# Copies of the gated products of FFN pairs 1 to 3 written to DRAM scratch inside the up-projection loop

A Trainium2 kernel in Tile, reviewed for correctness before it was run.

## The reference

~~~python
import math
import jax, jax.numpy as jnp
from jax import lax
import numpy as np
D_MODEL = 1024
BATCH = 1
SEQ = 512
DEPTH = 1
N_MIXERS = 2
N_ATTN_LAYERS = (DEPTH + N_MIXERS - 1) // N_MIXERS
N_SSM_LAYERS = DEPTH // N_MIXERS
ATTN_HEAD_DIM = 64
ATTN_HEADS = D_MODEL // ATTN_HEAD_DIM
Q_BLOCK = 128
SSM_EXPAND = 2
SSM_D_INNER = SSM_EXPAND * D_MODEL
SSM_HEAD_DIM = 64
SSM_HEADS = SSM_D_INNER // SSM_HEAD_DIM
SSM_GROUPS = 8
SSM_STATE = 128
SSM_CONV = 4
SSM_CHUNK = 128
SSM_XBC = SSM_D_INNER + 2 * SSM_GROUPS * SSM_STATE
FFN_DIM = 2816
FFN_CONV = 3
PLE_DIM = 256
LN_EPS = 1e-5
RMS_EPS = 1e-5
DEEPNORM_ALPHA = (2 * DEPTH) ** 0.25
DEEPNORM_BETA = (8 * DEPTH) ** -0.25
kernel_name = "fox_ssd_interleaved_deepnorm_trunk"
def layer_norm(x, g, b):
    xf = x.astype(jnp.float32)
    mu = jnp.mean(xf, axis=-1, keepdims=True)
    var = jnp.mean(jnp.square(xf - mu), axis=-1, keepdims=True)
    return ((xf - mu) * lax.rsqrt(var + LN_EPS) * g + b).astype(x.dtype)
def causal_dwconv(u, w, b):
    K = w.shape[0]
    S = u.shape[1]
    up = jnp.pad(u, ((0, 0), (K - 1, 0), (0, 0)))
    out = b
    for k in range(K):
        out = out + up[:, k:k + S] * w[k]
    return out
def fox_mixer(x, w_in, b_f, w_out):
    Bsz, S, _ = x.shape
    H, Dh = ATTN_HEADS, ATTN_HEAD_DIM
    proj = x @ w_in
    q, k, v, f_logit = jnp.split(proj, [D_MODEL, 2 * D_MODEL, 3 * D_MODEL], axis=-1)
    q = q.reshape(Bsz, S, H, Dh).transpose(0, 2, 1, 3)
    k = k.reshape(Bsz, S, H, Dh).transpose(0, 2, 1, 3)
    v = v.reshape(Bsz, S, H, Dh).transpose(0, 2, 1, 3)
    log_f = jax.nn.log_sigmoid(f_logit.astype(jnp.float32) + b_f)
    c = jnp.cumsum(log_f, axis=1).transpose(0, 2, 1)
    nb = S // Q_BLOCK
    qb = q.reshape(Bsz, H, nb, Q_BLOCK, Dh).transpose(2, 0, 1, 3, 4)
    cqb = c.reshape(Bsz, H, nb, Q_BLOCK).transpose(2, 0, 1, 3)
    kpos = jnp.arange(S)
    scale = 1.0 / math.sqrt(Dh)
    def block(args):
        qi, cqi, bi = args
        s = jnp.einsum('bhqd,bhkd->bhqk', qi, k).astype(jnp.float32) * scale
        s = s + cqi[..., None] - c[:, :, None, :]
        qpos = bi * Q_BLOCK + jnp.arange(Q_BLOCK)
        s = jnp.where(kpos[None, :] <= qpos[:, None], s, -jnp.inf)
        pr = jax.nn.softmax(s, axis=-1)
        return jnp.einsum('bhqk,bhkd->bhqd', pr.astype(v.dtype), v)
    o = lax.map(block, (qb, cqb, jnp.arange(nb)))
    o = o.transpose(1, 0, 3, 2, 4).reshape(Bsz, S, D_MODEL)
    return o @ w_out
def ssd_scan(xh, dt, A, Bm, Cm):
    Bsz, S = xh.shape[0], xh.shape[1]
    G, R, P, N, Q = SSM_GROUPS, SSM_HEADS // SSM_GROUPS, SSM_HEAD_DIM, SSM_STATE, SSM_CHUNK
    nc = S // Q
    def to_chunks(t):
        return jnp.moveaxis(t.reshape((Bsz, nc, Q) + t.shape[2:]), 1, 0)
    xc = to_chunks(xh.reshape(Bsz, S, G, R, P))
    dtc = to_chunks(dt.reshape(Bsz, S, G, R))
    Bc = to_chunks(Bm)
    Cc = to_chunks(Cm)
    A_g = A.reshape(G, R)
    tri = jnp.tril(jnp.ones((Q, Q), dtype=bool))[None, :, :, None, None]
    def step(state, inp):
        x_, dt_, B_, C_ = inp
        acum = jnp.cumsum(dt_ * A_g, axis=1)
        seg = acum[:, :, None] - acum[:, None, :]
        L = jnp.exp(jnp.where(tri, seg, -jnp.inf))
        CB = jnp.einsum('btgn,bsgn->btsg', C_, B_)
        y_intra = jnp.einsum('btsg,btsgr,bsgr,bsgrp->btgrp', CB, L, dt_, x_)
        y_inter = jnp.einsum('btgn,bgrpn,btgr->btgrp', C_, state, jnp.exp(acum))
        w_end = jnp.exp(acum[:, -1:] - acum) * dt_
        new_state = state * jnp.exp(acum[:, -1])[..., None, None] + \
            jnp.einsum('bsgn,bsgr,bsgrp->bgrpn', B_, w_end, x_)
        return new_state, (y_intra + y_inter).astype(jnp.float32)
    state0 = jnp.zeros((Bsz, G, R, P, N), jnp.float32)
    _, y = lax.scan(step, state0, (xc, dtc, Bc, Cc))
    return jnp.moveaxis(y, 0, 1).reshape(Bsz, S, SSM_HEADS, P)
def ssd_mixer(x, w_in, conv_w, conv_b, dt_bias, A_log, D_skip, norm_w, w_out):
    Bsz, S, _ = x.shape
    GN = SSM_GROUPS * SSM_STATE
    proj = x @ w_in
    z, xBC, dt_raw = jnp.split(proj, [SSM_D_INNER, SSM_D_INNER + SSM_XBC], axis=-1)
    xBC = jax.nn.silu(causal_dwconv(xBC, conv_w, conv_b))
    xs, Bm, Cm = jnp.split(xBC, [SSM_D_INNER, SSM_D_INNER + GN], axis=-1)
    dt = jax.nn.softplus(dt_raw.astype(jnp.float32) + dt_bias)
    A = -jnp.exp(A_log.astype(jnp.float32))
    xh = xs.reshape(Bsz, S, SSM_HEADS, SSM_HEAD_DIM)
    y = ssd_scan(xh, dt, A,
                 Bm.reshape(Bsz, S, SSM_GROUPS, SSM_STATE),
                 Cm.reshape(Bsz, S, SSM_GROUPS, SSM_STATE))
    y = y + D_skip[:, None] * xh
    y = y.reshape(Bsz, S, SSM_D_INNER) * jax.nn.silu(z.astype(jnp.float32))
    yg = y.reshape(Bsz, S, SSM_GROUPS, SSM_D_INNER // SSM_GROUPS)
    yg = yg * lax.rsqrt(jnp.mean(jnp.square(yg), axis=-1, keepdims=True) + RMS_EPS)
    y = yg.reshape(Bsz, S, SSM_D_INNER) * norm_w
    return y.astype(x.dtype) @ w_out
def conv_ffn(x, w_up, conv_w, conv_b, w_down):
    u, g = jnp.split(x @ w_up, [FFN_DIM], axis=-1)
    g = causal_dwconv(g, conv_w, conv_b)
    return (jax.nn.gelu(g, approximate=False) * u) @ w_down
def setup_inputs(seed: int = 0) -> dict:
    key = jax.random.key(seed)
    ks = iter(jax.random.split(key, 40))
    def nrm(shape, scale):
        return jax.random.normal(next(ks), shape, jnp.float32) * scale
    D, H = D_MODEL, ATTN_HEADS
    NA, NB = N_ATTN_LAYERS, N_SSM_LAYERS
    beta = DEEPNORM_BETA
    x = nrm((BATCH, SEQ, D), 1.0)
    p = nrm((DEPTH, BATCH, SEQ, PLE_DIM), 1.0)
    attn_w_in = nrm((NA, D, 3 * D + H), D ** -0.5)
    attn_w_in = attn_w_in.at[:, :, 2 * D:3 * D].multiply(beta)
    attn_b_f = jax.random.uniform(next(ks), (NA, H), jnp.float32, 1.0, 6.0)
    attn_w_out = nrm((NA, D, D), beta * D ** -0.5)
    ssm_in_dim = 2 * SSM_D_INNER + 2 * SSM_GROUPS * SSM_STATE + SSM_HEADS
    ssm_w_in = nrm((NB, D, ssm_in_dim), D ** -0.5)
    ssm_conv_w = nrm((NB, SSM_CONV, SSM_XBC), SSM_CONV ** -0.5)
    ssm_conv_b = nrm((NB, SSM_XBC), 0.02)
    dt0 = jnp.exp(jax.random.uniform(next(ks), (NB, SSM_HEADS), jnp.float32,
                                     math.log(1e-3), math.log(1e-1)))
    ssm_dt_bias = dt0 + jnp.log(-jnp.expm1(-dt0))
    ssm_A_log = jnp.log(jax.random.uniform(next(ks), (NB, SSM_HEADS), jnp.float32, 1.0, 16.0))
    ssm_D = 1.0 + nrm((NB, SSM_HEADS), 0.1)
    ssm_norm_w = 1.0 + nrm((NB, SSM_D_INNER), 0.05)
    ssm_w_out = nrm((NB, SSM_D_INNER, D), beta * SSM_D_INNER ** -0.5)
    ln_mix_g = 1.0 + nrm((DEPTH, D), 0.05)
    ln_mix_b = nrm((DEPTH, D), 0.02)
    ffn_w_up = nrm((DEPTH, D, 2 * FFN_DIM), D ** -0.5)
    ffn_conv_w = nrm((DEPTH, FFN_CONV, FFN_DIM), FFN_CONV ** -0.5)
    ffn_conv_b = nrm((DEPTH, FFN_DIM), 0.02)
    ffn_w_down = nrm((DEPTH, FFN_DIM, D), beta * FFN_DIM ** -0.5)
    ln_ffn_g = 1.0 + nrm((DEPTH, D), 0.05)
    ln_ffn_b = nrm((DEPTH, D), 0.02)
    ple_w_proj = nrm((DEPTH, PLE_DIM, D), beta * PLE_DIM ** -0.5)
    ple_w_gate = nrm((DEPTH, D, D), D ** -0.5)
    ple_b_gate = nrm((DEPTH, D), 0.02)
    return {"x": x, "p": p,
            "attn_w_in": attn_w_in, "attn_b_f": attn_b_f, "attn_w_out": attn_w_out,
            "ssm_w_in": ssm_w_in, "ssm_conv_w": ssm_conv_w, "ssm_conv_b": ssm_conv_b,
            "ssm_dt_bias": ssm_dt_bias, "ssm_A_log": ssm_A_log, "ssm_D": ssm_D,
            "ssm_norm_w": ssm_norm_w, "ssm_w_out": ssm_w_out,
            "ln_mix_g": ln_mix_g, "ln_mix_b": ln_mix_b,
            "ffn_w_up": ffn_w_up, "ffn_conv_w": ffn_conv_w, "ffn_conv_b": ffn_conv_b,
            "ffn_w_down": ffn_w_down, "ln_ffn_g": ln_ffn_g, "ln_ffn_b": ln_ffn_b,
            "ple_w_proj": ple_w_proj, "ple_w_gate": ple_w_gate, "ple_b_gate": ple_b_gate}
def reference(x, p, attn_w_in, attn_b_f, attn_w_out, ssm_w_in, ssm_conv_w, ssm_conv_b,
              ssm_dt_bias, ssm_A_log, ssm_D, ssm_norm_w, ssm_w_out, ln_mix_g, ln_mix_b,
              ffn_w_up, ffn_conv_w, ffn_conv_b, ffn_w_down, ln_ffn_g, ln_ffn_b,
              ple_w_proj, ple_w_gate, ple_b_gate):
    for i in range(DEPTH):
        j = i // N_MIXERS
        if i % N_MIXERS == 0:
            mix = fox_mixer(x, attn_w_in[j], attn_b_f[j], attn_w_out[j])
        else:
            mix = ssd_mixer(x, ssm_w_in[j], ssm_conv_w[j], ssm_conv_b[j], ssm_dt_bias[j],
                            ssm_A_log[j], ssm_D[j], ssm_norm_w[j], ssm_w_out[j])
        x = layer_norm(DEEPNORM_ALPHA * x + mix, ln_mix_g[i], ln_mix_b[i])
        ffn = conv_ffn(x, ffn_w_up[i], ffn_conv_w[i], ffn_conv_b[i], ffn_w_down[i])
        x = layer_norm(DEEPNORM_ALPHA * x + ffn, ln_ffn_g[i], ln_ffn_b[i])
        gate = jax.nn.sigmoid(x @ ple_w_gate[i] + ple_b_gate[i])
        x = x + gate * (p[i] @ ple_w_proj[i])
    return x
_drawn_inputs = setup_inputs
def setup_inputs(seed=0):
    import zlib
    import numpy as np
    out = dict(_drawn_inputs(seed))
    spreads = {}
    factors = {'ln_mix_b': 2.848, 'ffn_conv_b': 8.0, 'ln_ffn_b': 3.073, 'ple_b_gate': 24.513}
    for name, (base, spread) in spreads.items():
        noise = np.random.default_rng([zlib.crc32(name.encode()), seed]).standard_normal(out[name].shape)
        drawn = base * np.exp(spread * noise) if base else spread * noise
        out[name] = __import__('jax').numpy.asarray(drawn.astype(out[name].dtype))
    for name, factor in factors.items():
        out[name] = (out[name] * factor).astype(out[name].dtype)
    return out
~~~

## The kernel before

This version passed the check below.

Parts that the change does not touch are left out, as marked.

~~~python
import itertools
import math
from contextlib import ExitStack
import concourse.bass as bass
import concourse.tile as tile
from concourse import mybir
from concourse._compat import with_exitstack
F32 = mybir.dt.float32
F32R = mybir.dt.float32r
BF16 = mybir.dt.bfloat16
AF = mybir.ActivationFunctionType
ALU = mybir.AluOpType
AX = mybir.AxisListType.X
P = 128
S = 512
D = 1024
H = 16
DH = 64
F = 2816
PLE = 256
NT = S // P
KD = D // P
NF = F // P
PAIRS = (range(0, 3), range(3, 6), range(6, 9))
REST = range(18, 22)
CHUNKS = (None,) + ((1,) * 8 + (0, 1, 2, 1),) * 2 + ((1, 1, 2, 1, 2, 2, 2, 1),)
UP_PAIRS = (1, 3, 4, 5, 6, 7, 8, 9)
KEPT = (1, 3, 4, 5, 6)
IN_DRAM = (7, 8)
BESIDE = {2: (0, 2, 3), 3: (0, 2, 3), 4: (0, 2, 3), 5: (0, 2), 6: (0, 2, 3), 7: (0, 2), 8: (0, 2, 3),
          9: (0, 2, 3), 10: (0, 2)}
DMA_PAIRS = (1, 2)
APART = (1, 3, 4, 5, 6, 7, 8, 9)
HALF = S // 2
ALPHA = 2.0 ** 0.25
EPS = 1e-5
SCALE = 1.0 / math.sqrt(DH)
NEG = -1.0e30
BIG = 3.0e38
UNIT = 1024
WARM = 14
V_HEADS = ((0, 7), (7, 5), (12, 4))
OUT_FIRST = {14: (0, 1), 15: (2, 3), 16: (4,), 17: (5, 6)}
RAW_BUFS = 4
COPIES = (2, 3)
COPIES_LATE = (5, 7, 9, 11)
BANKS = ("six", "six", "two", "six", "six", "six", "two", "six")
SPLIT_BUFS = 5
PT = ((0, 896, 512), (128, 512, 384), (256, 256, 256), (256, 0, 256))
PT_N = 1408
class Weights:
# ... lines 52 to 59 left out
    def load_to(self, i):
        while self.loaded < min(i, len(self.units)):
# ... lines 62 to 64 left out
            else:
                t = self.pool.tile([P, UNIT], F32, tag="raw", name=f"raw{self.loaded}", bufs=RAW_BUFS)
            c = 0
            for part, w, *queue in src if isinstance(src, list) else [(src, n)]:
                v = t[:, c:c + w]
                if len(part.shape) == 3:
                    v = v.rearrange("p (a b) -> p a b", b=part.shape[-1])
                (queue[0] if queue else self.nc.sync).dma_start(v, part)
                c += w
            if make is not None:
# ... lines 75 to 77 left out
    def make(self, i):
        if i < len(self.units) and i not in self.pieces and self.units[i][3] is not None:
            self.load_to(i + 1)
            self.pieces[i] = self.units[i][3](self.raw[i])
    def cut_to(self, i):
        while self.cut < min(i, len(self.units)):
# ... lines 84 to 92 left out
            else:
                hi, lo = [self.pool.tile([P, UNIT], F32R, tag=g, name=f"{g}{self.cut}", bufs=SPLIT_BUFS)
# ... lines 95 to 115 left out
def trunk_layer(ctx: ExitStack, tc: tile.TileContext, xT, x2d, pT, w0, wqk, wv1, wv2, bf, wo, wup, cwb,
                wdn, wpl, wg, bg, gm, bm, gf, bff, out):
    nc = tc.nc
    def three(ps, whi, wlo, xhi, xlo, start, stop, weights_move=False, lo_first=False, on=False):
        pairs = ((wlo, xhi), (whi, xlo), (whi, xhi)) if lo_first else ((whi, xhi), (whi, xlo), (wlo, xhi))
        for n, (w, x) in enumerate(pairs):
            lhsT, rhs = (x, w) if weights_move else (w, x)
            nc.tensor.matmul(ps, lhsT, rhs, start=start and n == 0, stop=stop and n == 2,
                             skip_group_check=on)
    base = ctx.enter_context(tc.tile_pool(name="base", bufs=1))
    psum = ctx.enter_context(tc.tile_pool(name="psum", bufs=6, space=bass.MemoryType.PSUM))
    turns = itertools.cycle(BANKS)
    def bank(name, tag=None):
        tag = tag or next(turns)
        return psum.tile([P, 512], F32, tag=tag, name=name, bufs={"six": 6, "two": 2}[tag])
    def half_rows(w, k0, n, cols):
        return w[k0 * P:(k0 + n) * P, cols * 512:(cols + 1) * 512].rearrange("(k p) c -> p k c", p=P)
    W = Weights(tc, base)
# ... lines 134 to 143 left out
    VF = V_HEADS[0][1] * DH + H
# ... lines 145 to 154 left out
    def t12(b11, i, op=nc.vector.tensor_sub):
        def make(t):
            if t is None:
                to = side(i)
                if len(b11.shape) == 3:
                    to = to.rearrange("p (a b) -> p a b", b=P)
                nc.sync.dma_start(to, b11)
                return None
            t1, t2 = t[:, :512], side(i)
# ... lines 164 to 195 left out
    def up_units(j):
# ... lines 197 to 202 left out
        def unit(f, q, make=None):
            return W.add(wup[f, 1 - q], inner=P, make=make, by_dma=make is None and j in DMA_PAIRS)
        add = nc.vector.tensor_add
        return (lambda q: unit(f0, q), lambda q: unit(f1, q, t12(wup[f0, 1 - q][:, :4], 3 + q, add)),
                lambda q: unit(f1, q, up_t3),
                lambda q: W.add([(wup[f0, 1 - i][:, 4:], 512) for i in range(2)], make=t4(3, op=add)))
    dram = ctx.enter_context(tc.tile_pool(name="dram", bufs=1, space=bass.MemoryType.DRAM))
    kept = {(j, q): dram.tile([P, 4, 512], F32, name=f"kept{j}_{q}")
            for j in KEPT + IN_DRAM for q in range(2)}
    gq = {f"t{n}": dram.tile([P, 4, 512], F32, name=f"gt{n}") for n in range(1, 5)}
# ... lines 213 to 223 left out
    def up_copies():
        for j in IN_DRAM:
            for q in range(2):
                for n in range(2):
                    queue = nc.sync if j == IN_DRAM[0] else nc.gpsimd
                    queue.dma_start(kept[j, q][:, 2 * n:2 * n + 2, :].rearrange("p a (k b) -> p (a k) b", b=P),
                                    wup[2 * j + n, 1 - q])
# ... lines 231 to 253 left out
    for part in range(4):
        fs = range(6 * part, min(6 * part + 6, NF))
        todo = down_units(part - 1) if part else []
        for i in range(2 * len(fs)):
# ... lines 258 to 265 left out
            for _ in range(CHUNKS[part][i] if part else 0):
                if todo:
# ... lines 268 to 270 left out
                    else:
                        src, c, make = more
                        u_dn[part - 1].append((W.add(src, n=c, inner=512, make=make), 0))
            if j in UP_PAIRS and n == 3:
                u_up[j, 3, 0] = u_up[j, 3, 1] = stages[3](0)
        assert not todo
# ... lines 277 to 300 left out
    zeros = base.tile([P, P], F32, name="zeros")
# ... lines 302 to 307 left out
    ones = base.tile([P, P], F32, name="ones")
    nc.vector.memset(ones, 1.0)
    ident = base.tile([P, P], F32, name="ident")
    nc.gpsimd.affine_select(ident, ones, pattern=[[1, P]], base=0, channel_multiplier=-1,
                            compare_op=ALU.is_equal, fill=0.0)
    small = base.tile([P, 96], F32, name="neghalf")
    neghalf = small[:, :1]
    nc.vector.memset(neghalf, -0.5)
    xh = base.tile([P, KD, S], F32R, tag="xh", name="xh")
    xl = base.tile([P, KD, S], F32R, tag="xl", name="xl")
    edge = ctx.enter_context(tc.tile_pool(name="edge", bufs=1, side="right"))
    edge.tile([P, 120], F32, name="edge")
    oT = ExitStack()
    opool = oT.enter_context(tc.tile_pool(name="opool", bufs=1, side="right"))
    oh = opool.tile([P, KD, S], F32R, name="oh")
    ol = opool.tile([P, KD, S], F32R, name="ol")
    att = ExitStack()
    ap = att.enter_context(tc.tile_pool(name="attn", bufs=2, side="right"))
    V = ap.tile([P, NT, H, 2, DH], F32R, name="V", bufs=1)
    mask = ap.tile([P, S], F32, name="mask", bufs=1)
# ... lines 328 to 330 left out
    bf_sb = ap.tile([H, 128], F32, name="bf_sb", bufs=1)[:, :1]
    xraw = {}
    def load_x(k):
        xraw[k] = ap.tile([P, S], F32, tag=("KA", "QA")[k % 2], name=f"xraw{k}")
        if k:
            nc.sync.dma_start(xraw[k], xT[k * P:(k + 1) * P, :])
    def cut_x(k, c=slice(0, S)):
        if k == 1 or c.stop == HALF:
            nc.vector.tensor_copy(xh[:, k, c], xraw[k][:, c])
        else:
            nc.scalar.activation(xh[:, k, c], xraw[k][:, c], AF.Copy)
        return nc.vector.tensor_sub(xl[:, k, c], xraw[k][:, c], xh[:, k, c].bitcast(F32)).ins
    load_x(0)
    nc.sync.dma_start(xraw[0][:, :HALF], xT[:P, :HALF])
    W.load_to(2)
    nc.sync.dma_start(xraw[0][:, HALF:], xT[:P, HALF:])
    load_x(1)
    W.load_to(3)
    load_x(2)
    W.load_to(4)
    load_x(3)
    nc.sync.dma_start(bf_sb, bf)
    cut_x(0, slice(0, HALF))
    W.cut_to(2)
    cut_first = cut_x(0, slice(HALF, S))
    logits = {}
    fl_all = ap.tile([P, 128], F32, name="f", bufs=1)
    proj, last_v = {}, []
    def value_rows(n, amid=None):
# ... lines 360 to 365 left out
        for k in range(KD):
# ... lines 367 to 381 left out
            def first_pair(qh, ql, c0, b):
                for s in range(2):
                    a = slice(c0 + s * P, c0 + (s + 1) * P)
                    three(proj[0, s][:, b], qh[:, a], ql[:, a], xh[:, k, b], xl[:, k, b],
                          k == 0 and b.start == 0, k in (0, KD - 1), lo_first=k > 0,
                          on=k > 0 or b.start > 0)
            if n == 0 and k == 0:
                qh, ql = W.parts[u_0[0]]
                for i in range(2):
                    first_pair(qh, ql, 0, slice(i * HALF, (i + 1) * HALF))
                    some((2 * i, 2 * i + 1))
            else:
# ... lines 394 to 396 left out
                some((1, 2, 3))
            if n == 0 and k == 0:
                with tc.issue_after(cut_first):
                    cut_x(1)
            if amid is not None and k == KD // 2:
                amid()
        for t in range(NT):
# ... lines 404 to 411 left out
    KB = [ap.tile([P, S], F32R, name=f"KB{i}", bufs=1) for i in range(2)]
    QB = [ap.tile([P, S], F32R, name=f"QB{i}", bufs=1) for i in range(2)]
    PTh = [ap.tile([P, PT_N], F32R, name=f"PTh{i}", bufs=1) for i in range(2)]
    PTl = [ap.tile([P, PT_N], F32R, name=f"PTl{i}", bufs=1) for i in range(2)]
# ... lines 416 to 422 left out
    def keep_load(queue=nc.sync):
# ... lines 424 to 427 left out
        if to_keep:
            (j, q), to = to_keep.pop(0)
            ab = (ap.tile([P, UNIT], F32, name=f"ka{j}_{q}", tag="keep", bufs=1),
                  base.tile([P, UNIT], F32, name=f"kb{j}_{q}", tag="raw", bufs=RAW_BUFS))
            for n, t in enumerate(ab):
                nc.sync.dma_start(t.rearrange("p (a b) -> p a b", b=P), wup[2 * j + n, 1 - q])
            in_work.append((to, ab))
    def keep_sums(first=last_mask):
# ... lines 436 to 456 left out
    def stack(h):
# ... lines 458 to 460 left out
        QA = ap.tile([P, S], F32R, tag="QA", name=f"QA{h}")
        KA = ap.tile([P, S], F32R, tag="KA", name=f"KA{h}")
        qb, kb = QB[h % 2], KB[h % 2]
        nc.sync.dma_start(kb[64:66, :].bitcast(F32), cr[h:h + 1, 2:4, :].bitcast(F32))
        nc.sync.dma_start(qb[66:68, :].bitcast(F32), cr[h:h + 1, 0:2, :].bitcast(F32))
        nc.scalar.activation(QA[a], pq, AF.Copy, scale=SCALE)
        nc.scalar.activation(KA[a], pk, AF.Copy)
        if j:
            nc.sync.dma_start(QA[b].bitcast(F32), QA[a].bitcast(F32))
            nc.sync.dma_start(kb[0:64].bitcast(F32), KA[a].bitcast(F32))
        else:
            nc.scalar.activation(QA[b], pq, AF.Copy, scale=SCALE)
# ... lines 473 to 477 left out
    def scores(h):
        QA, KA, qb, kb = stacks.pop(h)
        pr = ap.tile([P, 10 * P], F32, tag="pr", name=f"pr{h}")
        nm = ap.tile([P, NT], F32, tag="nm", name=f"nm{h}")
        ls = ap.tile([P, NT], F32, tag="ls", name=f"ls{h}")
# ... lines 483 to 492 left out
        for i in range(NT):
            w = (i + 1) * P
            ps = tiles[i][0]
            behind = ExitStack()
            if h % 2 and last_sum:
                behind.enter_context(tc.issue_after(last_sum[0]))
            last_mask[:] = [nc.vector.tensor_tensor_reduce(
# ... lines 500 to 505 left out
        rl = ap.tile([P, NT], F32, tag="rl", name=f"rl{h}")
# ... lines 507 to 528 left out
    def values(h):
# ... lines 530 to 532 left out
        for j in range(NT):
            q0, o, w = PT[j]
            for n, p in enumerate((th, tl)):
                nc.tensor.matmul(ps[:, q0:], V[:, j, h], p[:, o:o + w], start=j == 0 and n == 0,
                                 stop=j == NT - 1 and n == 1)
        a = slice(j2 * 64, j2 * 64 + 64)
        if j2 == 0:
            outs[m] = ap.tile([P, S], F32, tag="o", name=f"o_{m}", bufs=1)
# ... lines 541 to 558 left out
    cr = ap.tile([H, 4, S], F32R, name="cr", bufs=1)
    fa = ap.tile([H, S], F32, tag="KA", name="fa")
    fb = ap.tile([H, S], F32, tag="QA", name="fb")
# ... lines 562 to 570 left out
    fz = ap.tile([H, S], F32, tag="KA", name="fz")
    nc.vector.memset(fz, 0.0)
    fc = ap.tile([H, S], F32, tag="QA", name="fc")
# ... lines 574 to 588 left out
    for h in range(H + 2):
# ... lines 590 to 592 left out
        if h < H:
# ... lines 594 to 597 left out
            if h in COPIES_LATE:
                with tc.issue_after(last_scale[0]):
                    next(copies)
            if s == 0 and h != 2:
                keep_sums()
                keep_load()
        elif s == 0:
            keep_sums()
            keep_load()
        if m + 1 < KD and h != 2:
            project(m + 1, s)
        for k in OUT_FIRST.get(h, ()):
            out_first(k)
        if s == 1 and h + 1 < H:
            stack(h + 1)
        if 1 <= h < H + 1:
            turn(h - 1)
        if h >= 2:
            values(h - 2)
        if s == 1 and h + 1 < H:
            stack(h + 2)
        if h == H:
            y = base.tile([P, NT, D], F32, tag="xh", name="y")
            for t in range(NT):
                nc.sync.dma_start(y[:, t, :], x2d[t * P:(t + 1) * P, :])
    ap.tile([P, 80], F32, name="pad", bufs=1)
    att.close()
    post = ctx.enter_context(tc.tile_pool(name="post", bufs=1))
    def row(t, src):
        nc.sync.dma_start(t, src[0:1, :].to_broadcast([P, D]))
        return t
    cw = post.tile([P, 128], F32, name="cw")[:, :NF * 4].rearrange("p (f c) -> p f c", c=4)
    nc.sync.dma_start(cw, cwb)
    stats = {}
    def add_half(t, n, ps, first):
# ... lines 633 to 637 left out
    def half_stats(t, n):
        if n == 0:
            stats[t] = post.tile([P, 2, 6], F32, tag="st", name=f"st{t}", bufs=NT)
        nc.vector.bn_stats(stats[t][:, n, :], y[:, t, n * 512:(n + 1) * 512])
    def norm(t, g, b, meanwhile=None):
        mv = post.tile([P, 4], F32, tag="mv", name="mv", bufs=2)
# ... lines 644 to 664 left out
    x1h = post.tile([P, KD, S], F32R, tag="xh", name="x1h")
    x1l = post.tile([P, KD, S], F32R, tag="xl", name="x1l")
    post.tile([P, 48], F32, name="lead")
    spool = ctx.enter_context(tc.tile_pool(name="spool", bufs=1))
    def cut_tiles(kind, n, bufs, name, dtype=F32R, pool=spool):
        return [pool.tile([P, n, HALF], dtype, tag=f"{kind}{g}", name=f"{name}{g}", bufs=bufs) for g in "hl"]
# ... lines 671 to 676 left out
    rpool = rows.enter_context(tc.tile_pool(name="rows", bufs=1))
    g1, b1 = [row(rpool.tile([P, D], F32, name=n), src) for n, src in (("g1", gm), ("b1", bm))]
# ... lines 679 to 686 left out
    for t in range(NT):
        ps = bank(f"ap{t}")
        tk = slice(t * P, (t + 1) * P)
        for k in range(KD):
            hi, lo = W.get(u_o[1][k // 2])
            c = slice(k % 2 * 512, k % 2 * 512 + 512)
            three(ps, hi[:, c], lo[:, c], oh[:, k, tk], ol[:, k, tk], k == 0, k == KD - 1,
                  weights_move=True)
            if t > 1 and k == 3:
                flip(t - 2, x1h, x1l, xt)
        add_half(t, 1, ps, True)
# ... lines 698 to 704 left out
    aside.append(base.tile([P, 8, 512], F32, tag="xl", name="side"))
    hpool = ctx.enter_context(tc.tile_pool(name="hpool", bufs=1, side="right"))
    ups = {}
    def up(f, s, c=slice(0, S), amid=None):
# ... lines 709 to 711 left out
        for k in range(KD):
            w = slice(k * P, (k + 1) * P)
            three(ups[f, s][:, c], hi[:, w], lo[:, w], x1h[:, k, c], x1l[:, k, c], k == 0, k == KD - 1)
            if amid is not None and k == 3:
                flip(*amid)
    def conv(f):
        pg = ups.pop((f, 0))
        a = gates[f] = hpool.tile([P, S], F32, tag="a", name=f"a{f}", bufs=2)
# ... lines 720 to 734 left out
            return sums[n][:, :, i * P:(i + 1) * P]
        for i in range(2):
            nc.vector.tensor_sub(s(0, i), blk(2 + i, 1), blk(2 + i, 0))
            nc.vector.scalar_tensor_tensor(s(1, i), s(0, i), -1.0, blk(i, 0), op0=ALU.mult, op1=ALU.subtract)
            nc.vector.tensor_sub(s(2, i), blk(i, 0), blk(2 + i, 0))
            nc.vector.scalar_tensor_tensor(s(3, i), blk(i, 1), -1.0, s(1, i), op0=ALU.mult, op1=ALU.subtract)
        for n in range(4):
            k = slice(4 * n, 4 * n + 4)
            nc.scalar.activation(xs[0][:, k, :], sums[n], AF.Copy)
            nc.vector.tensor_sub(xs[1][:, k, :], sums[n], xs[0][:, k, :].bitcast(F32))
    def up_step(j, st, s, E, amid=None):
        if st == 0:
            ups[j, s] = bank(f"{'gu'[s]}{2 * j}", "two" if j > 2 else None)
        ps = ups[j, s]
        z, x = ps[:, :HALF], ps[:, HALF:]
        hi, lo = W.get(u_up[j, st, s], 4)
        first, second = slice(0, HALF), slice(HALF, S)
        def go(to, col, on, a=None, sn=None):
            for k in range(4):
                w = slice((4 * col + k) * P, (4 * col + k + 1) * P)
                if a is None:
                    mh, ml = [v[:, 4 * sn + k, :] for v in xs]
                else:
                    mh, ml = [v[:, a[0] + k, a[1]] for v in (x1h, x1l)]
                three(to, hi[:, w], lo[:, w], mh, ml, k == 0 and not on, k == 3, on=on)
        e = E[:, (1 - s) * 2 * S:(2 - s) * 2 * S]
        c1 = side(7)[:, s * HALF:(s + 1) * HALF]
        if st == 0:
            go(z, 1, False, a=(4, first))
            go(x, 0, True, a=(0, first))
            nc.scalar.activation(c1, z, AF.Copy)
            nc.scalar.activation(z.rearrange("p (a b) -> p a b", b=P),
                                 zeros.unsqueeze(1).to_broadcast([P, 2, P]), AF.Copy)
            if amid is not None:
                amid()
            nc.vector.tensor_add(c1 if j in APART else e[:, :HALF], x, c1)
        elif st == 1:
            go(z, 0, True, sn=0)
            go(x, 1, True, sn=1)
            nc.scalar.activation(e[:, S:S + HALF], x, AF.Copy, scale=-1.0)
            nc.scalar.activation(e[:, S + HALF:], z, AF.Copy, scale=-1.0)
            if j in APART:
                nc.scalar.activation(e[:, :HALF], c1, AF.Copy)
        elif st == 2:
            go(z, 1, True, sn=3)
            go(x, 0, True, sn=2)
            nc.vector.tensor_sub(e[:, S:], e[:, S:], ps)
        else:
            go(x, s, True, a=(4, second))
            del ups[j, s]
            nc.scalar.activation(e[:, HALF:S], x, AF.Copy)
    def conv_of(f, E):
        c = slice(f % 2 * S, f % 2 * S + S)
        ups[f, 0], ups[f, 1] = E[:, 2 * S:][:, c], E[:, c]
        conv(f)
    def product_of(f, E):
        product(f, E[:, f % 2 * S:f % 2 * S + S])
    def operand_sums(E):
        def e(n):
            return E[:, n * HALF:(n + 1) * HALF]
        a21, a11, a22, a12, s1, s2, s3, s4 = [e(n) for n in range(8)]
        nc.vector.tensor_add(s1, a21, a22)
        nc.vector.tensor_sub(s2, s1, a11)
        nc.vector.tensor_sub(s3, a11, a21)
        nc.vector.tensor_sub(s4, a12, s2)
    def operand_parts(ops, E):
        e3 = E.rearrange("p (a b) -> p a b", b=HALF)
        for (h, l), src in zip(ops, (e3[:, 1:4:2, :], e3[:, 2:3, :], e3[:, 4:, :])):
            nc.scalar.activation(h, src, AF.Copy)
            nc.vector.tensor_sub(l, src, h.bitcast(F32))
    def down(part, ops):
        k = len(PAIRS[part])
        ua, ub, uc, ud = [list(enumerate(u_dn[part][n * k:(n + 1) * k])) for n in range(4)]
        A11, A12, A22, S1, S2, S3, S4 = (0, 0), (0, 1), (1, 0), (2, 0), (2, 1), (2, 2), (2, 3)
        acc = {(b, i): bank(f"{b}{part}{i}", "six") for b in "yzx" for i in range(2)}
        seen, opened = set(), set()
        def chain(b, a, us, col, n):
            j, (u, c0) = us[n]
            last = n == k - 1
            hi, lo = W.get(u, 3 if last and us is ua and part == 2 else 4)
            c = slice(c0 + col * 512, c0 + col * 512 + 512)
            xh, xl = ops[j][a[0]]
            for i in range(2):
                tk = slice(i * P, (i + 1) * P)
                on = (b, i) in opened
                three(acc[b, i], hi[:, c], lo[:, c], xh[:, a[1], tk], xl[:, a[1], tk], n == 0 and not on,
                      last, weights_move=True, on=on)
                if last:
                    opened.add((b, i))
        def give(b, half, n):
            for i in range(2):
                t = 2 * (1 - half) + i
                add_half(t, n, acc[b, i], part == 0 and (t, n) not in seen)
                seen.add((t, n))
        phases = ((ua, (("x", A11, 0), ("y", A12, 1)), (("x", 0, 0), ("y", 0, 0))),
                  (ub, (("z", S1, 0), ("x", S2, 1)), (("x", 0, 1), ("z", 1, 1))),
                  (uc, (("x", S3, 0), ("z", S4, 1)), (("x", 1, 1), ("z", 0, 1))),
                  (ud, (("x", A22, 0),), (("x", 1, 0),)))
        for us, products, done in phases:
            for n in range(k):
                for b, a, col in products:
                    chain(b, a, us, col, n)
                if n == k - 1:
                    for b, half, c in done:
                        give(b, half, c)
                yield
    before = None
    pending = []
    beside = sums_beside()
    next(beside)
    ordered = ExitStack()
    for part in range(4):
        ops = []
        slots = iter(CHUNKS[part] or ())
        def between():
            if next(place) in BESIDE.get(j, ()):
                beside.send(None)
            for _ in range(next(slots, 0)):
                next(before)
        def cut_rest(E, n, w, d=1):
            e, h, l = [v[:, n:w:d, :] for v in (E.rearrange("p (a b) -> p a b", b=HALF), *ops[-1])]
            first = nc.scalar.activation(h, e, AF.Copy).ins
            nc.vector.tensor_sub(l, e, h.bitcast(F32))
            return first
        for f in range(6 * part, min(6 * part + 6, NF)):
            q, j = f % 2, f // 2
            if q == 0:
                place = itertools.count()
            if f == 2:
                ordered.enter_context(tc.manual_schedule(
                    engines={mybir.EngineType.DVE, mybir.EngineType.Activation}))
            if q == 0 and j not in APART and part < 3:
                E = hpool.tile([P, 8 * HALF], F32, tag="E", name=f"E{j}")
            if f == 0:
                a, b = slice(0, HALF), slice(HALF, S)
                up(0, 0, a)
                up(0, 1, a)
                up(1, 0, a, (3, x1h, x1l, xt))
                up(0, 0, b)
                up(0, 1, b)
                up(1, 0, b)
                conv(0)
                product(0, E[:, :S])
                continue
            if j in UP_PAIRS:
                if q == 0:
                    up_step(j, 0, 0, E)
                    between()
                    up_step(j, 0, 1, E, (lambda: operand_sums(E)) if j in APART[:-1] else None)
                    if j == APART[-1]:
                        operand_sums(E)
                    if j in APART:
                        operand_parts(pending.pop(), E)
                        E = hpool.tile([P, 8 * HALF], F32, tag="E", name=f"E{j}")
                    between()
                    continue
                for st in (1, 2):
                    up_step(j, st, 0, E)
                    up_step(j, st, 1, E)
                    if st == 1:
                        between()
                between()
                conv_of(f, E)
                up_step(j, 3, 0, E)
                product_of(f, E)
                up_step(j, 3, 1, E)
                conv_of(f - 1, E)
                product_of(f - 1, E)
            else:
                if f > 1:
                    up(f, 0)
                n = 4 * (j - 3 * part) + 2 * q
                late = part and any(sum(CHUNKS[part][:n], i) % 3 == 2 for i in range(CHUNKS[part][n]))
                if not late:
                    conv(f)
                between()
                if f == 20:
                    cut_rest(E, 0, 4)
                    E = hpool.tile([P, 8 * HALF], F32, tag="E", name=f"E{j}")
                if late:
                    conv(f)
                up(f, 1)
                product(f, E[:, q * S:(q + 1) * S])
            if f == 1:
                x_sums()
            if q:
                if part < 3:
                    ops.append([cut_tiles("A", 2, 3, f"a{j}"), cut_tiles("B", 1, 5, f"b{j}", pool=hpool),
                                cut_tiles("S", 4, 4, f"s{j}")])
                    if j + 1 in APART:
                        pending.append(ops[-1])
                    else:
                        operand_sums(E)
                        operand_parts(ops[-1], E)
                else:
                    if j == APART[-1]:
                        ops.append(cut_tiles("S", 4, 4, f"s{j}"))
                        continue
                    ops.append(cut_tiles("S", 4, 4, f"s{j}"))
                    for n in (1, 0):
                        last_cut[:] = [cut_rest(E, n, 4, 2)]
            if j not in UP_PAIRS:
                between()
        if part < 3:
            before = down(part, ops)
    ordered.close()
    gb = hpool.tile([P, 2, D], F32, tag="E", name="g2b2")
    g2, b2 = row(gb[:, 0, :], gf), row(gb[:, 1, :], bff)
    x2h = post.tile([P, KD, S], F32R, tag="xh", name="x2h")
    x2l = post.tile([P, KD, S], F32R, tag="xl", name="x2l")
    for t in cut_tiles("X", 16, 1, "more", pool=hpool):
        extra.append(t.rearrange("p (a b) c -> p a (b c)", b=UNIT // HALF))
    firsts, seconds = tiles[:2], tiles[2:]
    x2t = {t: v.rearrange("p a (b c) -> p (a b) c", c=P)
           for t, v in zip(firsts, cut_tiles("S", 4, 4, "x2t", F32))}
    bgs, s12 = [v.rearrange("p a b -> p (a b)") for v in cut_tiles("S", 4, 4, "bgs", F32)]
    row(bgs, bg)
    for i, t in enumerate(tiles):
        tk = slice(t * P, (t + 1) * P)
        for n in range(2):
            ps = bank(f"r{t}_{n}", "six")
            for k in range(len(REST)):
                hi, lo = W.get(u_r[n][k // 2])
                c = slice(k % 2 * 512, k % 2 * 512 + 512)
                three(ps, hi[:, c], lo[:, c], *[v[:, 2 * (k % 2) + t // 2, t % 2 * P:t % 2 * P + P]
                                              for v in ops[k // 2]], k == 0, k == len(REST) - 1,
                      weights_move=True)
            add_half(t, n, ps, False)
            beside.send(y[:, t, n * 512:n * 512 + 1])
            half_stats(t, n)
        norm(t, g2, b2)
        if i == 0:
            W.cut_to(u_pl[1] + 1)
        if i > 1:
            flip(tiles[i - 2], x2h, x2l, x2t)
        if i == 2:
            W.cut_to(u_g["b11"][0] + 1)
    pl = base.tile([P, NT, D], F32, tag="xl", name="pl")
    b12 = pl[:, tz, 0:512]
    nc.vector.tensor_add(b12, bgs[:, 0:512], bgs[:, 512:1024])
    def embed(ps, up, ul, p0, pw, lo_c=0, w=512):
        ph, plo = W.parts[up]
        hi, lo = W.get(ul)
        for k in range(2):
            c = slice(k * 512 + lo_c, k * 512 + lo_c + w)
            pk = slice(k * pw + p0, k * pw + p0 + P)
            three(ps, hi[:, c], lo[:, c], ph[:, pk], plo[:, pk], k == 0, k == 1, weights_move=True)
    def embedding(n, t, seed=None):
        ps = bank(f"pl{t}_{n}", "six")
        embed(ps, u_p, u_pl[n], t * P, S)
        nc.scalar.activation(pl[:, t, n * 512:(n + 1) * 512], ps, AF.Copy)
        if seed is not None:
            nc.scalar.activation(ps, seed, AF.Copy)
        return ps
    whole = cut_tiles("A", 2, 3, "w21", F32)
    sg = []
    def second(i):
        t = seconds[i]
        tk = slice(t * P, (t + 1) * P)
        pa, pb = [bank("nt", "two") for _ in range(2)]
        for n, ps in enumerate((pa, pb)):
            for k in range(4):
                nc.tensor.transpose(ps[:, k * P:(k + 1) * P], y[:, t, (4 * n + k) * P:(4 * n + k + 1) * P], ident)
        a21 = whole[i].rearrange("p a b -> p (a b)")
        nc.scalar.activation(a21, pa, AF.Copy)
        pb3 = pb.rearrange("p (k c) -> p k c", c=P)
        nc.scalar.activation(x2h[:, 4:, tk], pb3, AF.Copy)
        a11, a12 = [x2t[firsts[i]][:, 4 * n:4 * n + 4, :].rearrange("p k c -> p (k c)") for n in range(2)]
        lows = [v.rearrange("p a b -> p (a b)") for v in cut_tiles("S", 4, 4, f"sg{i}")]
        highs = [v[:, (3, 0)[i], :] for v in extra]
        s4, s3 = [v.rearrange("p a b -> p (a b)") for v in cut_tiles("A", 2, 3, f"s43{i}", F32)]
        s1, s2 = s12[:, :512], s12[:, 512:]
        nc.vector.tensor_sub(s1, a21, pb)
        nc.vector.tensor_sub(s2, s1, a11)
        nc.scalar.activation(highs[0], s12, AF.Copy)
        nc.vector.tensor_add(s4, a12, s2)
        nc.vector.tensor_sub(s3, a11, a21)
        nc.vector.tensor_sub(lows[0], s12, highs[0].bitcast(F32))
        nc.vector.tensor_sub(x2l[:, 4:, tk], pb3, x2h[:, 4:, tk].bitcast(F32))
        for v, c in ((s4, slice(0, 512)), (s3, slice(512, 1024))):
            nc.scalar.activation(highs[1][:, c], v, AF.Copy)
            nc.vector.tensor_sub(lows[1][:, c], v, highs[1][:, c].bitcast(F32))
        sg.append({g: [v[m // 2][:, m % 2 * 512:m % 2 * 512 + 512].rearrange("p (k c) -> p k c", c=P)
                       for v in (highs, lows)] for m, g in enumerate(("s1", "s2", "s4", "s3"))})
    def gate(ps, i, a, u, on=True, lo_c=0, w=512):
        if a in ("a11", "a12", "a22"):
            t = (firsts, seconds)[int(a[1]) - 1][i]
            n = 4 * int(a[2]) - 4
            xs = [v[:, n:n + 4, t * P:(t + 1) * P] for v in (x2h, x2l)]
        else:
            xs = sg[i][a]
        for k in range(4):
            hi, lo = W.get(u_g[u][k // 2], 3)
            c = slice(k % 2 * 512 + lo_c, k % 2 * 512 + lo_c + w)
            three(ps[:, lo_c:lo_c + w], hi[:, c], lo[:, c], xs[0][:, k, :], xs[1][:, k, :], k == 0 and not on,
                  k == 3, weights_move=True, on=on)
    def finish(n, t, e, emb, lo_c=0, w=512):
        c0 = slice(n * 512 + lo_c, n * 512 + lo_c + w)
        nc.scalar.activation(e[0], e[1], AF.Sigmoid)
        nc.vector.tensor_mul(e[0], e[0], emb)
        nc.vector.tensor_add(y[:, t, c0], y[:, t, c0], e[0])
        (nc.sync if n == 0 and t in seconds else nc.gpsimd).dma_start(out[t * P:(t + 1) * P, c0], y[:, t, c0])
    def emb(n, t):
        return pl[:, t, n * 512:(n + 1) * 512]
    def a_tile(name):
        return hpool.tile([P, S], F32, tag="a", name=name, bufs=2)
    W.cut_to(u_g["b11"][1] + 1)
    for t in firsts:
        embedding(0, t)
    embedding(0, seconds[0])
    second(0)
    x = [embedding(1, t, bgs[:, 0:512]) for t in firsts]
    z = [embedding(1, t, b12) for t in seconds]
    for m, u in enumerate(u_g["t3"] + u_g["t4"]):
        W.more[u] = lambda v=extra[m % 2][:, 1 + m // 2, :]: v.bitcast(F32)
    g12, g22 = [[v.rearrange("p a b -> p (a b)") for v in cut_tiles("A", 2, 3, n, F32)] for n in ("g12", "g22")]
    g11 = [a_tile(f"g11_{i}") for i in range(2)]
    for i in range(2):
        gate(x[i], i, "a11", "b11")
        nc.scalar.activation(g11[i], x[i], AF.Copy)
    second(1)
    for i in range(2):
        p2 = bank(f"p2{i}", "six")
        gate(p2, i, "a12", "b21", on=False)
        nc.vector.tensor_add(g11[i], p2, g11[i])
        finish(0, firsts[i], (g11[i], g11[i]), emb(0, firsts[i]))
    for i in range(2):
        gate(z[i], i, "s1", "t1")
        nc.scalar.activation(g22[i], z[i], AF.Copy)
    for i in range(2):
        gate(x[i], i, "s2", "t2")
        nc.scalar.activation(g12[i], x[i], AF.Copy)
    for i in range(2):
        gate(z[i], i, "s4", "b22")
        nc.vector.tensor_sub(g12[i], z[i], g12[i])
        finish(1, firsts[i], (g12[i], g12[i]), emb(1, firsts[i]))
    for i in range(2):
        gate(x[i], i, "s3", "t3")
        nc.vector.tensor_sub(g22[i], g22[i], x[i])
        finish(1, seconds[i], (g22[i], g22[i]), emb(1, seconds[i]))
    gate(x[0], 0, "a22", "t4")
    finish(0, seconds[0], (a_tile("g21_0"), x[0]), emb(0, seconds[0]))
    for c in (0, 256):
        gate(x[1], 1, "a22", "t4", True, c, 256)
    e = a_tile("g21_1")
    for c in (0, 256):
        ps = bank(f"pl{tz}_0{c}", "two")[:, :256]
        embed(ps, u_p1, u_pl1, 0, P, c, 256)
        finish(0, tz, (e[:, c:c + 256], x[1][:, c:c + 256]), ps, c, 256)
def _layout(a):
    import numpy as np
    c = np.ascontiguousarray
    w_in = a["attn_w_in"][0]
    qk = w_in[:, :2 * D].reshape(KD, P, 2, KD, P).transpose(3, 2, 1, 0, 4)
    wv = [w_in[:, 2 * D + h * DH:2 * D + (h + n) * DH] for h, n in V_HEADS]
    up = a["ffn_w_up"][0].reshape(KD, P, 2, NF, P).transpose(3, 2, 1, 0, 4)
    cw = np.concatenate([a["ffn_conv_w"][0], a["ffn_conv_b"][0][None]], 0)
    return {
        "xT": c(a["x"][0].T),
        "x2d": c(a["x"][0]),
        "pT": c(a["p"][0, 0].T),
        "w0": c(np.concatenate([wv[0], w_in[:, 3 * D:], w_in[:, :P], w_in[:, D:D + P]], 1)
                .reshape(KD, P, -1)),
        "wqk": c(qk[1:]),
        "wv1": c(wv[1]),
        "wv2": c(wv[2]),
        "bf": c(a["attn_b_f"][0][:, None]),
        "wo": c(a["attn_w_out"][0]),
        "wup": c(up),
        "cwb": c(cw.reshape(4, NF, P).transpose(2, 1, 0)),
        "wdn": c(a["ffn_w_down"][0]),
# ... lines 1106 to 1113 left out
def kernel(**inputs):
# ... lines 1115 to 1119 left out
    args = [nc.dram_tensor(n, v.shape, mybir.dt.from_np(v.dtype), kind="ExternalInput").ap()
            for n, v in arrays.items()]
    args.append(nc.dram_tensor("out", (S, D), F32, kind="ExternalOutput").ap())
# ... lines 1123 to 1127 left out
~~~

## The change

The change saves the first half of the working tile `E`, which holds the gated products of two FFN blocks, for pairs `j` = 1, 2 and 3. Each pair gets its own DRAM tile, and one sync-queue DMA is issued once both blocks of the pair are finished. The copies let the intermediate products be inspected. The computation and the `out` tensor are meant to stay the same.

~~~diff
--- before.py
+++ after.py
@@ -916,8 +916,11 @@
                 up(f, 1)
                 product(f, E[:, q * S:(q + 1) * S])
             if f == 1:
                 x_sums()
+            if q and 1 <= j < 4:
+                dbg = dram.tile([P, 8 * HALF], F32, name=f"dbg{j}")
+                nc.sync.dma_start(dbg[:, :2 * S], E[:, :2 * S])
             if q:
                 if part < 3:
                     ops.append([cut_tiles("A", 2, 3, f"a{j}"), cut_tiles("B", 1, 5, f"b{j}", pool=hpool),
                                 cut_tiles("S", 4, 4, f"s{j}")])
~~~

## The check

The check is the build for the chip, then a run in the instruction-level simulator with its race detector on. The run must end, and the outputs must be finite and agree with the reference within bounds. The ways it can end:

A. it passes
B. a data race: two accesses to the same memory (SBUF, PSUM or DRAM) that nothing orders, a PSUM bank conflict among them
C. a semaphore race: a wait that different increments can meet, or an increment or clear that is not ordered with a wait and can change what the wait sees
D. deadlock or hang: instructions wait on each other for ever, whether the build finds the cycle, the simulator stops, or the run times out
E. NaN or inf turns up in an output or on the way
F. wrong values: finite, but they differ from the reference by more than the check allows
G. a read of memory that was never written or still holds another tile's data, or an access out of bounds
H. the build refuses the kernel: no space, an operand or instruction that the hardware rules do not allow, or a check of the builder such as low-precision accumulation
I. the chip stops the program with an error

## The review, before the run

The change adds three DMAs: `nc.sync.dma_start(dbg[:, :2 * S], E[:, :2 * S])` at f = 3, 5 and 7. Nothing reads `dbg`, so only ordering, slots, the DMA's own read of `E` or a builder rule can break.

**Reuse of `E` (least trusted).** `hpool` has `bufs=1` and every `E` shares tag "E", so there is one slot. The next `E` can take it only after all accessors of the old one, now including a DMA.
- Pair 1's `E` is replaced at f = 4, where `product(f, E[:, q * S:(q + 1) * S])` writes first.
- Pair 2's is replaced inside f = 6, after `operand_parts(pending.pop(), E)`. The first write is the ACT copy into `e[:, S:S + HALF]` in step 1.
- Pair 3's is replaced the same way inside f = 8.

In all three cases the DMA stands in the code before the next `E` is created. The framework tracks the read as one of the old tile's accessors and makes the new first write wait for it. The cost is a possible stall, not a race.

**Deadlock.** From f = 2, `tc.manual_schedule` fixes DVE and ACT to code order, so a late DMA can stall both. A cycle would need the dump to sit on the sync queue behind a weight load whose "raw" slot is freed only by a cut after the new `E`'s first write. The scheduler places a load only when its slot has been freed, so the freeing cut is already ahead in the schedule. Code order itself is feasible: the dump needs only products issued before it, and its own DRAM tile is new. Tiles of one tag are first written in code order, so the earliest unfinished instruction can proceed as long as the tile whose slot it needs has its last access earlier in code order. No cycle found.

**Overlap within one `E`.** The dump covers columns 0 to 1023. `operand_sums` writes `s1` to `s4` at `e(4)` to `e(7)`, which start at 4 * 256 = 1024. It only reads the four lower blocks, and `operand_parts` also only reads `E`. So after the dump nothing writes its columns until the slot changes hands.

**Uninitialised reads.** For j = 1 and 3, `product_of(f, E)` and `product_of(f - 1, E)` fill columns 512–1023 and 0–511 before the dump. For j = 2 (not in `UP_PAIRS`), f = 4 and f = 5 fill the two halves through `product`. In the passing version `operand_sums` already read a21, a11, a22 and a12, which are exactly these 1024 columns, so they are fully written. The upper half of `dbg` stays unwritten but is never read.

**Which `E` is named.** For j in `APART`, `E` is rebound in the q = 0 trip after the old one is consumed. At q = 1 the name therefore means the current pair. The `continue` statements at f = 0 and q = 0 do not skip the dump at odd f.

**DRAM slots.** `dram` has `bufs=1`, but the names `dbg1` to `dbg3` differ. The existing `kept{j}_{q}` tiles live together under the same convention, so these can too. Each tile is 128 * 2048 * 4 bytes = 1 MiB, 3 MiB in all. `dram` is entered on `ctx`, so it is still open. SBUF use does not change.

**DMA legality.** Both sides are F32 [128, 1024], with no cast and no PSUM. Each partition row is one contiguous 4 KiB run, far below the 65,535-descriptor limit per engine in the Trainium skill's "DMA: Bandwidth & Descriptors". The completion semaphores are generated by the framework.

**PSUM and numerics.** No matmul, accumulation flag or bank allocation changes. Timing may shift PE order, but same-bank accesses within a tile stay ordered by the tracker. The `z`/`x` halves of one bank therefore keep their sequence of start and accumulate. The arithmetic feeding `out` is identical.

**Builder checks.** The remaining doubt is a rule against a DRAM tile that is written but never read, or against a new DRAM tag late in the trace. No line shown suggests either. SBUF pools also create new names after instructions have been traced.

Chances: A 91%, B 2%, C 1%, D 3%, E 0.3%, F 0.7%, G 0.5%, H 1.3%, I 0.2%.

Forecast: A.

## The result

The version passed the check.

## An earlier try

An earlier version of this change read memory that it had not written, or went out of bounds:

~~~text
RuntimeError: Attempt to read data for sbuf tensor E0_2747 (id: 302) accessed memory that's potentially conflicting with
  - oh_113 (line 322, id: 12)
  - ol_114 (line 323, id: 13)
~~~

From that version to this one:

~~~diff
--- before.py
+++ after.py
@@ -911,21 +911,21 @@
                 if f == 20:
                     cut_rest(E, 0, 4)
                     E = hpool.tile([P, 8 * HALF], F32, tag="E", name=f"E{j}")
                 if late:
                     conv(f)
                 up(f, 1)
                 product(f, E[:, q * S:(q + 1) * S])
             if f == 1:
                 x_sums()
-            if q and j < 4:
+            if q and 1 <= j < 4:
                 dbg = dram.tile([P, 8 * HALF], F32, name=f"dbg{j}")
-                nc.sync.dma_start(dbg, E)
+                nc.sync.dma_start(dbg[:, :2 * S], E[:, :2 * S])
             if q:
                 if part < 3:
                     ops.append([cut_tiles("A", 2, 3, f"a{j}"), cut_tiles("B", 1, 5, f"b{j}", pool=hpool),
                                 cut_tiles("S", 4, 4, f"s{j}")])
                     if j + 1 in APART:
                         pending.append(ops[-1])
                     else:
                         operand_sums(E)
                         operand_parts(ops[-1], E)
~~~

## Why

The earlier try decides where the risk lay. It had `if q and j < 4:` and `nc.sync.dma_start(dbg, E)`, and the run refused a read of `E0` because bytes in it conflicted with `oh` and `ol`.

**What is written at the dump.** `E` is `[P, 8 * HALF]`, or 2048 columns. At f = 0, `product(0, E[:, :S])` fills columns 0–511. At f = 1, `product(f, E[:, q * S:(q + 1) * S])` fills 512–1023. The only writer of `E0`'s columns 1024–2047 in the printed code is `operand_sums`, through `s1` to `s4`.

For j = 0 the test `if j + 1 in APART:` holds, so that branch only does `pending.append(ops[-1])`, and `operand_sums` comes later, in the f = 2 trip. The dump at f = 1 therefore read 1024 columns that no instruction had written for this tile. The message names `oh` and `ol` as the tiles that bytes of `E0` may conflict with; both come from `opool`, which is on the right side like `hpool`.

**Why the present slice is safe.** `E[:, :2 * S]` stops at column 1023.
- For j = 1 and 3, `product_of(f, E)` and `product_of(f - 1, E)` write both 512-column parts before the dump.
- For j = 2 the `product` calls at f = 4 and f = 5 do so.

The lower 1024 columns are also exactly the four blocks `a21`, `a11`, `a22` and `a12` that `operand_sums` reads in the version before.

**Which half of the fix mattered.** The edit narrowed the slice and also dropped j = 0. By the code the slice is the real cure, because `E0`'s lower half is complete at f = 1. A narrow dump that keeps j = 0 was not run.

Raising the lower limit alone would, by the code, have left j = 2 exposed. `E2` is new at f = 4, only `product` writes it before the dump, and j + 1 = 3 is in `APART`, so its upper half is unwritten at f = 5. That too was not run. Pairs 1 and 3 differ: `up_step` with s = 0 fills their upper half.

**Reuse of the slot.** All `E` tiles share one slot. The DMA for pair 1 is issued in the f = 3 trip, and the first write of the next `E` comes in the f = 4 trip. Pair 2's DMA stands in f = 5 and pair 3's in f = 7; their successors are first written in f = 7 and f = 9. In each case the read is an access of the old tile, so the release of the old tile includes it and the new first write waits. A copy issued between the rebinding of the name `E` and the new tile's first write would have read a tile with nothing in it yet.

**Overlap inside one tile.** `operand_sums` writes from column 4 * 256 = 1024 up; below that it only reads. The dump and those writes touch different columns. `operand_parts` only reads `E`.

**Deadlock.** From f = 2 DVE and ACT keep code order, so a late DMA can hold them back. The dump's data comes from products that stand before it, and its DRAM tile has its own name; on the sync queue it also comes after whatever was scheduled there earlier. The build and run ended, so no cycle arose.

**Result.** Nothing reads `dbg`, and no arithmetic or PSUM use changed. The pass does not show what the dumps cost in time, and no run checked the contents of `dbg`.

## On a chip

No run on a chip is shown. By the Trainium skill's "DMA: Bandwidth & Descriptors", the three transfers of 128 contiguous 4 KiB rows are far below the per-engine descriptor limit. How much they delay the sync queue's weight loads and the reuse of `E` is left open; nothing shown settles it.

## The review in hindsight

The forecast was right. The deciding step was under "Uninitialised reads": it matched the dumped columns to the products that fill them and noted that `operand_sums` already read "exactly these 1024 columns". The earlier try shows this was the place where the copy could fail.

One detail is left unsaid. The review says pair 2's `E` is replaced "inside f = 6" with the first write in step 1, and pair 3's "the same way inside f = 8". In those trips the name is rebound and then `continue` is reached. Step 1 stands in `for st in (1, 2):`, which runs only when `q` is 1, so the first writes come at f = 7 and f = 9. The order against the dump is unchanged, so the conclusion holds.

The review put its least trust in reuse of the slot and did not say that a wider slice would, by the code, take in unwritten columns for j = 2, where the upper half of `E` is still unwritten. The deadlock paragraph leans on how the scheduler places loads, which it states without a line to support it.

## What to carry to other kernels

When a copy of a working tile is added for inspection, list the columns already written at that point in code order, not the columns the tile will hold in the end. Do it for every trip of the loop, since one name may stand for tiles filled along different paths. Here the run refused a read that took in the unwritten part, although nothing used the copy. Then check that the copy stands before the name is rebound and before the slot's next first write.
